# A change to a kernel

A Trainium2 kernel in raw Bass. Each change is traced through the code before it is run; then its result is given, and at the end why.

## The inputs

From the reference program:

~~~python
D_MODEL = 1024
BATCH = 1
SEQ = 512
DEPTH = 2
CHUNK = 64
Q_BLOCK = 128
PLE_DIM = 256
EPS = 1e-6
NEG_INF = -1e30
SGU_WIDTH = 512
SGU_GROUPS = 4
SGU_GROUP_DIM = SGU_WIDTH // SGU_GROUPS
SGU_BLOCK = 128
POOL_WINDOWS = (2, 4, 8, 16)
POOL_WIDTH = 512
POOL_GROUPS = len(POOL_WINDOWS)
POOL_GROUP_DIM = POOL_WIDTH // POOL_GROUPS
MLA_HEADS = 4
MLA_NOPE = 128
MLA_ROPE = 64
MLA_QK = MLA_NOPE + MLA_ROPE
MLA_V = 128
MLA_WIDTH = MLA_HEADS * MLA_V
MLA_Q_RANK = 256
MLA_KV_RANK = 128
ROPE_THETA = 10000.0
SB_HEADS = 4
SB_HEAD_DIM = 128
SB_WIDTH = SB_HEADS * SB_HEAD_DIM
N_BRANCH = 4
IN_SIZES = (SGU_WIDTH, SGU_WIDTH, SGU_WIDTH,
            POOL_WIDTH, POOL_WIDTH,
            MLA_Q_RANK, MLA_KV_RANK, MLA_ROPE, MLA_WIDTH,
            SB_WIDTH, SB_WIDTH, SB_WIDTH, SB_WIDTH,
            N_BRANCH * D_MODEL)
N_IN = sum(IN_SIZES)
kernel_name = 'hybrid_gated_parallel_streaming_block'
~~~

The reference program's inputs, by name, type and shape:

~~~text
x: float32 [1, 512, 1024]
p: float32 [2, 1, 512, 256]
positions: int32 [1, 512]
norm_g: float32 [2, 1024]
w_in: float32 [2, 1024, 9664]
ln_v_g: float32 [2, 512]
ln_v_b: float32 [2, 512]
sgu_w: float32 [2, 4, 128, 128]
sgu_b: float32 [2, 4, 128]
w_a_out: float32 [2, 512, 1024]
pool_w: float32 [2, 4, 128, 128]
pool_scale: float32 [2, 512]
w_b_out: float32 [2, 512, 1024]
cq_norm_g: float32 [2, 256]
w_uq: float32 [2, 256, 768]
ckv_norm_g: float32 [2, 128]
w_ukv: float32 [2, 128, 1024]
q_norm_g: float32 [2, 192]
k_norm_g: float32 [2, 192]
w_c_out: float32 [2, 512, 1024]
w_d_out: float32 [2, 512, 1024]
w_o: float32 [2, 1024, 1024]
w_ple: float32 [2, 256, 1024]
ple_norm_g: float32 [2, 1024]
w_ple_gate: float32 [2, 1024, 1024]
~~~

## The kernel

This version passes the check below. Parts that the changes do not touch are left out, as marked.

~~~python
from contextlib import ExitStack
import numpy as np
import concourse.bass as bass
from concourse import mybir
F32 = mybir.dt.float32
F32R = mybir.dt.float32r
BF16 = mybir.dt.bfloat16
I32 = mybir.dt.int32
ALU = mybir.AluOpType
ACT = mybir.ActivationFunctionType
AXIS_X = mybir.AxisListType.X
P = 128
D_MODEL, SEQ, DEPTH = 1024, 512, 2
KD = D_MODEL // P
TB = SEQ // P
G = 4
PLE = 256
ROPE = 64
HALF = ROPE // 2
QK = P + ROPE
EPS = 1e-6
NEG = -1e30
# ... lines 23 to 26 left out
LAT = 448
# ... lines 28 to 34 left out
RING = 4
# ... lines 36 to 57 left out
def columns(*parts):
    made, at = {}, 0
    for name, width in parts:
        made[name] = slice(at, at + width)
# ... lines 62 to 71 left out
ROW_AT = {3: 0, 2: 512, 0: 896, 1: 1024}
# ... lines 73 to 75 left out
MERGE_BANKS = (4, 5, 6, 0, 1, 2, 3, 7)
# ... lines 77 to 80 left out
ROUND = 12582912.0
def after(n):
    assert n >= 0
    return n + 1
class Steps:
    def __init__(self, done):
        self.done, self.n = done, 0
    def next(self):
        self.n += 1
        return self.n
def build(nc, x_in, p_in, pos_in, w_in, par_in, rows_in, const_in, out):
    ctx = ExitStack()
    with ctx:
        def sb(name, shape, dt=F32):
            return ctx.enter_context(nc.sbuf_tensor(name, shape, dt))
        K = 1024
        CH = 8 * P * 4
        ARENA = 85 * K
        WIDE = G * SEQ
# ... lines 100 to 104 left out
        w_hi_t = [sb(f"w_hi{s}", [P, 8, P], F32R) for s in range(RING)]
        ident = sb("ident", [P, P])
        ones = sb("ones", [P, P])
# ... lines 108 to 113 left out
        cs_tok = sb("cs_tok", [P, TB, 2, HALF])
# ... lines 115 to 120 left out
        gain_d = sb("gain_d", [P, 2 * ROPE])
        ring_at = (nc.sbuf_base + 127) // 128 * 128
        sb("arena", [P, (RING * CH + ARENA + 96) // 4])
        arena_at = ring_at + RING * CH
        def at(name, offset, shape, dt=F32, base=arena_at):
            return nc.alloc_sbuf_tensor_at(name, shape, dt, offset=base + offset)
# ... lines 127 to 133 stand in the diff
            assert o <= stop * K <= ARENA, (items, o)
            return made
        act_hi = at("act_hi", 0, [P, 2 * WIDE], F32R, act_at)
        act_lo = at("act_lo", 2 * WIDE * 4, [P, 2 * WIDE], F32R, act_at)
# ... lines 138 to 140 left out
        n_sq, n_acc, n_r = plan(24, 32, ("n_sq", [2, SEQ], F32), ("n_acc", [SEQ], F32), ("n_r", [SEQ], F32))
# ... lines 142 to 147 left out
        lat_t, krs, r_b, n_t, xh = plan(
            58, 79, ("lat_t", [TB, 3 * P], F32), ("krs", [TB, 2, HALF], F32), ("r_b", [SEQ], F32),
            ("n_t", [2, SEQ], F32), ("xh", [TB, SEQ], F32))
        (lat_sq,) = plan(71, 77, ("lat_sq", [TB, 3 * P], F32))
        near = plan(58, 64, ("pool_hi0", [SEQ], F32R), ("pool_lo0", [SEQ], F32R), ("pool_hi1", [SEQ], F32R))
        near += plan(69, 71, ("pool_lo1", [SEQ], F32R))
# ... lines 154 to 166 stand in the diff
            36, 60, *[(n, [PAIR, SEQ], F32R) for n in ("kn_hi", "kn_lo", "qn_hi", "qn_lo")],
            *[(n, [SEQ], F32R) for n in ("kr_hi", "kr_lo", "qr_hi", "qr_lo")])
        k_sq, q_sq = plan(36, 46, ("k_sq", [TB, PAIR, P], F32), ("q_sq", [TB, PAIR, QK], F32))
        k_tok, q_tok, k_rot, q_rot = plan(
            60, 72, ("k_tok", [TB, PAIR, P], F32), ("q_tok", [TB, PAIR, P], F32),
            ("k_rot", [TB, PAIR, 2, HALF], F32), ("q_rot", [TB, PAIR, 2, HALF], F32))
# ... lines 173 to 192 left out
        ps = ctx.enter_context(nc.psum_tensor("ps", [P, 8 * 512], F32))
        def bank(b, n=512):
            return ps[:, b * 512:b * 512 + n]
        def banks(b, n, width):
            return ps[:, b * 512:(b + n) * 512].rearrange("p (b c) -> p b c", b=n)[:, :, 0:width]
        def sem(name):
            return ctx.enter_context(nc.semaphore(name))
        def sems(names):
            return [sem(n) for n in names.split()]
        x_loaded = [sem(f"x_loaded{d}") for d in range(KD)]
        pos_loaded, par_loaded, const_loaded, rows_loaded, p_loaded, out_stored = sems(
            "pos_loaded par_loaded const_loaded rows_loaded p_loaded out_stored")
        first_hi_made, first_lo_made, last_half = sems("first_hi_made first_lo_made last_half")
        raw_loaded = [sem(f"raw_loaded{s}") for s in range(RING)]
# ... lines 207 to 214 stand in the diff
            "gain_diag gain_ready gain_taken windows_made h_scaled h_hi_made h_made")
        lat_squared, lat_var, lat_root, lat_scaled, lat_taken, lat_ready, lat_hi_made, lat_made = sems(
            "lat_squared lat_var lat_root lat_scaled lat_taken lat_ready lat_hi_made lat_made")
        ln_var, ln_root, ln_taken, ln_scaled, vn_hi_made, ln_made = sems(
            "ln_var ln_root ln_taken ln_scaled vn_hi_made ln_made")
        bx_hi_made, bx_made, v_ready, v_hi_made, v_made = sems("bx_hi_made bx_made v_ready v_hi_made v_made")
        w_ready, pool_hi_made, pool_made, p_ready, pooled, bz_tanh, b_made, b_hi_made, act_b_made = sems(
            "w_ready pool_hi_made pool_made p_ready pooled bz_tanh b_made b_hi_made act_b_made")
        mix_ready, mix_taken, krr_made = sems("mix_ready mix_taken krr_made")
        k_ready, k_squared, q_squared, q_taken, qk_var, qk_root, k_made, q_rotated = sems(
            "k_ready k_squared q_squared q_taken qk_var qk_root k_made q_rotated")
        t_ready, t_hi_made, t_made = sems("t_ready t_hi_made t_made")
        s_ready, s_max, exp_made, p_made, pt_ready, pt_hi_made, pt_made, oc_ready, oc_gated, oc_hi_made, act_c_made = sems(
            "s_ready s_max exp_made p_made pt_ready pt_hi_made pt_made oc_ready oc_gated oc_hi_made act_c_made")
        gb_tanh, yb_ready, yb_taken, cz_tanh, cz_taken = sems("gb_tanh yb_ready yb_taken cz_tanh cz_taken")
        dv_hi_made, dv_made, dq_made, dk_hi_made, dk_made = sems("dv_hi_made dv_made dq_made dk_hi_made dk_made")
        z_ready, z_masked, z_log, past_made, a_exp, at_ready, a_made, a_split, od_ready, od_gated, od_hi_made, act_d_made = sems(
            "z_ready z_masked z_log past_made a_exp at_ready a_made a_split od_ready od_gated od_hi_made act_d_made")
        az_tanh, az_taken, a_gated, a_hi_made, act_a_made, dz_tanh, dz_taken = sems(
            "az_tanh az_taken a_gated a_hi_made act_a_made dz_tanh dz_taken")
        g_tanh, y_ready, y_taken, m_done = sems("g_tanh y_ready y_taken m_done")
        x_moved, ple_hx_made, o_squared, o_summed, o_split, o_total, o_root, o_inv, p_split = sems(
            "x_moved ple_hx_made o_squared o_summed o_split o_total o_root o_inv p_split")
        e_ready, e_taken, gate_scaled, gate_tanh, x_made = sems("e_ready e_taken gate_scaled gate_tanh x_made")
        block = ctx.enter_context(nc.Block())
        def col(l, name, i=0):
            c = l * PARAMS + PC[name].start + i
            return par[:, c:c + 1]
# ... lines 243 to 247 left out
        def tile(t, i, n=SEQ):
            return t[:, i * n:(i + 1) * n]
        def number(l, name):
            return l * CHUNKS + AT[name]
# ... lines 252 to 254 left out
        def done(l, name):
            return slot_done[number(l, name) % RING]
        def low_made(c):
            if 0 < c < RING:
                return first_lo_made, after(c)
            return w_lo_made, after(c - (RING - 1) if c else 0)
# ... lines 261 to 300 left out
        loaded_at, so_far = {}, [0] * RING
# ... lines 302 to 307 left out
        def _(sync):
            def load(l, name):
# ... lines 310 to 312 left out
                for to, part in gathered(l, name):
                    sync.dma_start(to, part).then_inc(raw_loaded[c % RING], 16)
            def load_x(d):
                sync.dma_start(tile(x, d), x_in[:, d * SEQ:(d + 1) * SEQ]).then_inc(x_loaded[d], 16)
            load_x(0)
# ... lines 318 to 324 stand in the diff
                load(0, f"lat{i}")
                load_x(2 * i)
# ... lines 327 to 333 stand in the diff
                    if name == ROWS_BY:
                        if l:
                            sync.wait_ge(*end_of(l - 1, "wo7"))
                        sync.dma_start(rows[:], rows_in[l].partition_broadcast(P)).then_inc(rows_loaded, 16)
# ... lines 338 to 352 left out
        def _(pool):
            for l in range(DEPTH):
                for name in ORDER:
# ... lines 356 to 359 left out
                    pool.wait_ge(w_hi_made, after(c))
                    if c == 0:
                        pool.tensor_tensor(w_lo_t[0][:, 4:8, :], w_raw_t[0][:, 4:8, :],
                                           w_hi_t[0][:, 4:8, :].bitcast(F32), ALU.subtract).then_inc(w_lo_made, 1)
# ... lines 364 to 371 left out
                    if l == 0:
                        pool.wait_ge(consts_made, after(0))
# ... lines 374 to 379 left out
        def _(pe):
            def chunk(l, name):
                c = number(l, name)
                pe.wait_ge(*low_made(c))
                return w_hi_t[c % RING], w_lo_t[c % RING]
# ... lines 385 to 388 left out
            def project(l, name, b):
                w_hi, w_lo = chunk(l, name)
                for k in range(KD):
# ... lines 392 to 413 stand in the diff
                        s = slice(k * SEQ + t * P, k * SEQ + (t + 1) * P)
                        if l and k == 0 and name.startswith("lat"):
                            pe.wait_ge(x_moved, after((l - 1) * KD + 4 + t))
# ... lines 417 to 422 stand in the diff
                    pe.wait_ge(ones_made, after(0))
                else:
                    pe.wait_ge(gate_scaled, after(l * KD - 1))
                for t in range(TB):
                    last = pe.matmul(ps[:, 7 * 512 + t:7 * 512 + t + 1], tile(n_acc, t, P), ones[:, 0:1], start=True,
                                     stop=True)
                last.then_inc(n_total, 1)
            def rope_rows(l):
# ... lines 431 to 440 stand in the diff
                    pe.matmul(ps[:, 7 * 512:7 * 512 + P], ones[:], ones[:], start=True, stop=True)
            def windows(l, g, b):
                m = tile(window, g, BAND)
                o = b * 512
                ch = slice(g * P, (g + 1) * P)
                pe.matmul(ps[:, o + PAD:o + BAND], bx_hi[:, 0, ch], m[:, PAD:BAND], start=True, stop=False,
# ... lines 447 to 458 left out
            def pool_product(l, g, b):
                w_hi, w_lo = w_hi_t[number(l, "vp") % RING], w_lo_t[number(l, "vp") % RING]
                pe.wait_ge(pool_made, after(l * G + g))
                last = mm3(bank(b), w_hi[:, G + g, :], w_lo[:, G + g, :], pool_hi[g][:], pool_lo[g][:])
                last.then_inc(done(l, "vp") if g == G - 1 else p_ready, 1)
# ... lines 464 to 472 stand in the diff
                pe.wait_ge(n_diag, after(l))
                pe.wait_ge(lat_taken, after(l))
                pe.matmul(bank(0), ones_r[:], n_hi[:], start=True, stop=False)
                pe.matmul(bank(0), ones_r[:], n_lo[:], start=False, stop=True).then_inc(rb_ready, 1)
                project_rows(l, "av2", 2, hx_hi, hx_lo, 4)
# ... lines 478 to 492 left out
                w_hi, w_lo = chunk(l, "vp")
                pe.wait_ge(lat_made, after(l * 3))
                for t in range(TB):
                    pe.wait_ge(bx_made, after(l * TB + t))
                    mm3(bank(t), tile(ckvn_hi, t, P), tile(ckvn_lo, t, P), w_hi[:, 0:G, :],
                        w_lo[:, 0:G, :]).then_inc(v_ready, 1)
# ... lines 499 to 513 left out
                w_hi, w_lo = chunk(l, "mix")
                pe.wait_ge(ln_made, after(l * TB + TB - 1))
                for g, b in enumerate(MIX_BANKS):
# ... lines 517 to 521 left out
                    last.then_inc(mix_ready if g < G - 1 else done(l, "mix"), 1)
# ... lines 523 to 527 left out
            def branch_b(l, d, b, before, n):
# ... lines 529 to 537 left out
                last.then_inc(done(l, f"yb{d // 2}") if d % 2 else yb_ready, 1)
            def scores(n):
# ... lines 540 to 545 left out
                for b in (3, 2, 0, 1):
                    keys = (b + 1) * P
                    for q, k in ((qr_hi, kr_hi), (qr_hi, kr_lo), (qr_lo, kr_hi)):
                        for h in range(PAIR):
                            s = 3 * h * 512 + ROW_AT[b]
                            at_ = slice(h * ROPE, (h + 1) * ROPE)
# ... lines 552 to 564 left out
            def attend(n, head, b):
                pe.wait_ge(pt_made, after(n))
                at_ = (G + head) * SEQ
# ... lines 568 to 573 left out
            def pair_c(l, p):
                d, head, n, lp = 4 * p, PAIR * p, l * G + PAIR * p, l * 2 + p
                w_hi, w_lo = chunk(l, f"kq{p}")
# ... lines 577 to 737 left out
            def tail(l):
# ... lines 739 to 747 left out
                out_product(l, "wo0", 0, KD - 1, w0).then_inc(done(l, "wo0"), 1)
                out_product(l, "wo1", 1, KD - 1, w1).then_inc(done(l, "wo1"), 1)
                for d in range(2, KD):
# ... lines 751 to 755 left out
                    last.then_inc(done(l, f"wo{d}"), 1)
                pe.wait_ge(p_split, after(l))
                for d in range(KD):
                    if d % 4 == 0:
                        w_hi, w_lo = chunk(l, f"ple{d // 4}")
# ... lines 761 to 767 left out
                    last.then_inc(done(l, f"ple{d // 4}") if d % 4 == 3 else e_ready, 1)
# ... lines 769 to 772 left out
                for d in range(KD):
# ... lines 774 to 779 left out
                    if l + 1 == DEPTH and d == KD - 1:
                        w_hi, w_lo = chunk(l, f"gate{d}")
                        for u, b in enumerate((7, 3)):
# ... lines 783 to 786 left out
                            last.then_inc(done(l, f"gate{d}") if u else last_half, 1)
# ... lines 788 to 798 left out
        def _(act):
            made = [0]
            def weights_up_to(l, name, ahead=0):
                stop = min(number(l, name) + ahead + 1, DEPTH * CHUNKS)
                for c in range(made[0], stop):
                    s, n = c % RING, width(ORDER[c % CHUNKS])
                    act.wait_ge(raw_loaded[s], loaded_at[c])
                    act.activation(w_hi_t[s][:, 0:n, :], w_raw_t[s][:, 0:n, :], ACT.Copy).then_inc(w_hi_made, 1)
                made[0] = max(made[0], stop)
            def gained(l, d):
                act.activation(tile(act_hi, d), tile(x, d), ACT.Copy, scale=col(l, "norm", d)).then_inc(hx_hi_made, 1)
                if l or d > 1:
                    act.wait_ge(n_summed, after(l * KD + d - 2))
                act.activation(n_sq[:, d % 2, :], tile(x, d), ACT.Square).then_inc(n_squared, 1)
            act.dma_start(par[:], par_in).then_inc(par_loaded, 16)
            for to, part in gathered(0, "lat0"):
                act.dma_start(to, part).then_inc(raw_loaded[0], 16)
            act.wait_ge(par_loaded, 16)
            for d in range(KD):
                act.wait_ge(x_loaded[d], 16)
                if d:
                    gained(0, d)
# ... lines 821 to 827 stand in the diff
                if d in (1, 3, 5):
                    weights_up_to(0, f"lat{d // 2 + 1}")
            def front(l):
# ... lines 831 to 848 left out
                weights_up_to(l, "av3")
                act.wait_ge(*end_of(l, "av1"))
# ... lines 851 to 865 stand in the diff
                act.wait_ge(*end_of(l, "av3"))
                weights_up_to(l, "bx2")
# ... lines 868 to 871 left out
                def norm_high(t):
                    act.wait_ge(ln_scaled, after(l * TB + t))
                    act.activation(vn_hi[:, t, :], xh[:, t, :], ACT.Copy).then_inc(vn_hi_made, 1)
# ... lines 875 to 881 left out
                for t in range(TB):
                    act.activation(bx_hi[:, t, :], bank(t), ACT.Copy, scale=sm("r", t)).then_inc(bx_hi_made, 1)
                for u, (o, gain) in enumerate(((ckvn_hi[:], col(l, "ckv")), (cqn_hi[:, 0, :], col(l, "cq", 0)),
                                               (cqn_hi[:, 1, :], col(l, "cq", 1)))):
                    act.wait_ge(lat_ready, after(l * 3 + u))
                    act.activation(o, bank(4 + u), ACT.Copy, scale=gain).then_inc(lat_hi_made, 1)
# ... lines 888 to 894 left out
                for t in range(TB):
                    act.wait_ge(v_ready, after(l * TB + t))
                    act.activation(by_head(act_hi[:, WIDE:2 * WIDE], t), bank(t).rearrange("p (h c) -> p h c", h=G),
                                   ACT.Copy).then_inc(v_hi_made, 1)
                for g in range(G):
                    act.wait_ge(w_ready, after(l * G + (g if g < 2 else G - 1)))
                    act.activation(pool_hi[g][:], bank(WINDOW_BANKS[g]), ACT.Copy).then_inc(pool_hi_made, 1)
# ... lines 902 to 905 left out
                for g in range(G):
# ... lines 907 to 910 left out
                    act.activation(tile(pooled_t, g), bank(2 + g), ACT.Copy, scale=sm("pool_gain", g)).then_inc(
                        pooled, 1)
                def b_high(g):
                    act.wait_ge(b_made, after(l * G + g))
                    act.activation(tile(act_hi, g), bank(BZ_BANKS[g]), ACT.Copy).then_inc(b_hi_made, 1)
# ... lines 916 to 940 left out
            def keys_high(n, h):
                act.wait_ge(pt_ready, after(n))
                sc = 3 * h * 512
                for a, b in PIECES:
                    act.activation(pt_hi[:, a:b], ps[:, sc + a:sc + b], ACT.Copy).then_inc(pt_hi_made, 1)
# ... lines 946 to 950 left out
            def out_high(n, head, b):
                act.wait_ge(oc_gated, after(n))
                act.activation(tile(act_hi, G + head), bank(b), ACT.Copy).then_inc(oc_hi_made, 1)
# ... lines 954 to 1005 left out
            def heads_d(l):
                for i in range(4):
                    act.wait_ge(*end_of(l, f"dv{i}"))
                    if i == 3:
                        for t in range(TB):
                            act.activation(by_head(d_hi[:], t), bank(t).rearrange("p (h c) -> p h c", h=G),
                                           ACT.Copy).then_inc(dv_hi_made, 1)
# ... lines 1013 to 1018 left out
                for head in range(G):
                    n = l * G + head
                    magnitudes, exps = [], []
                    for k, (a, b) in enumerate(PIECES):
                        act.wait_ge(z_masked, after(n * 3 + k))
                        act.activation(z_s[:, a:b], ps[:, a:b], ACT.Abs).then_inc(act_step, 1)
                        magnitudes.append(own.next())
                    for (a, b), k in zip(PIECES, magnitudes):
                        act.wait_ge(act_step, k)
                        act.activation(z_s[:, a:b], z_s[:, a:b], ACT.Exp, scale=-1.0).then_inc(act_step, 1)
                        exps.append(own.next())
                    for (a, b), k in zip(PIECES, exps):
                        act.wait_ge(act_step, k)
# ... lines 1032 to 1046 left out
                    act.activation(tile(act_hi, head), bank(6), ACT.Copy).then_inc(a_hi_made, 1)
# ... lines 1048 to 1052 left out
                    for a, b in PIECES:
                        act.activation(s_hi[:, a:b], ps[:, a:b], ACT.Copy).then_inc(a_made, 1)
# ... lines 1055 to 1063 left out
                    act.activation(tile(d_hi, head), bank(3), ACT.Copy).then_inc(od_hi_made, 1)
# ... lines 1065 to 1081 left out
            def tail(l):
# ... lines 1083 to 1089 left out
                for d in range(KD):
# ... lines 1091 to 1094 left out
                    act.activation(e[:, d, :], bank(4 + d % 2), ACT.Copy).then_inc(e_taken, 1)
# ... lines 1096 to 1099 left out
                for d in range(KD + 1):
# ... lines 1101 to 1107 left out
                            act.activation(t, t, ACT.Tanh, scale=0.5).then_inc(gate_tanh, 1)
                    elif d < KD:
                        act.wait_ge(gate_scaled, after(n0 + d))
                        act.activation(o_t[:, d % 2, :], o_t[:, d % 2, :], ACT.Tanh, scale=0.5).then_inc(gate_tanh, 1)
                        weights_up_to(l, f"gate{d}", 3)
            own = Steps(act_step)
            own.next()
            for l in range(DEPTH):
                front(l)
                for p in range(G // PAIR):
                    pair_c(l, p)
                heads_d(l)
                merge(l)
                tail(l)
        @block.vector
        def _(dve):
            step = Steps(dve_step)
            def settle(op):
                op.then_inc(dve_step, 1)
                dve.wait_ge(dve_step, step.next())
            def low(o, src, hi_part):
                return dve.tensor_tensor(o, src, hi_part.bitcast(F32), ALU.subtract)
            def gained_low(o, src, gain, hi_part):
                return dve.scalar_tensor_tensor(o, src, gain, hi_part.bitcast(F32), ALU.mult, ALU.subtract)
            def gained(l, d):
                n = l * KD + d
                dve.wait_ge(hx_hi_made, after(n))
                gained_low(tile(act_lo, d), tile(x, d), col(l, "norm", d), tile(act_hi, d)).then_inc(hx_made, 1)
                dve.wait_ge(n_squared, after(n))
                if d == 0:
                    dve.tensor_copy(n_acc[:], n_sq[:, 0, :]).then_inc(n_summed, 1)
# ... lines 1139 to 1144 stand in the diff
                dve.tensor_copy(keep[:], c_st[:, CC["keep"]])
                settle(dve.tensor_tensor(mask_d[:], c_st[:, CC["mask_d"]], c_st[:, CC["ident"]], ALU.subtract))
                dve.tensor_scalar(mask_d[:], mask_d[:], -1.0, -NEG, ALU.add, ALU.mult).then_inc(consts_made, 1)
                dve.wait_ge(consts_made, after(0))
            def window_tables():
# ... lines 1150 to 1162 left out
                    dve.scalar_tensor_tensor(tile(window, g, BAND), band[:, g, :], 1.0 / (2 << g), e_pad[:], ALU.mult,
                                             ALU.subtract)
                settle(dve.tensor_tensor(edge[:], edge[:], over(e_pad[:, 0:PAD], [P, G, PAD], 1), ALU.subtract))
# ... lines 1166 to 1212 stand in the diff
                    n_var, 1)
                dve.wait_ge(n_var, after(l))
                dve.tensor_scalar(sm("eps_v"), sm("v"), EPS, None, ALU.mult)
# ... lines 1216 to 1229 stand in the diff
                dve.scalar_tensor_tensor(sm("lat_sum", TB, TB), sm("lat_sum", TB, TB), 1.0 / P, sm("eps_v"), ALU.mult,
                                         ALU.add).then_inc(lat_var, 1)
                dve.wait_ge(lat_root, after(l))
                settle(dve.reciprocal(sm("lat_inv"), sm("lat_root")))
                lat = banks(0, TB, LAT)
                dve.tensor_tensor(lat_t[:, :, 0:2 * P], lat[:, :, 0:2 * P], over(sm("lat_inv", 0, TB), [P, TB, 2 * P], 2),
                                  ALU.mult)
                dve.tensor_tensor(lat_t[:, :, 2 * P:3 * P], lat[:, :, 2 * P:3 * P],
                                  over(sm("lat_inv", TB, TB), [P, TB, P], 2), ALU.mult)
                dve.tensor_tensor(krs[:].rearrange("p t a c -> p t (a c)"), lat[:, :, 3 * P:LAT],
                                  over(sm("r"), [P, TB, ROPE], 2), ALU.mult).then_inc(lat_taken, 1)
                dve.wait_ge(lat_taken, after(l))
                flat = krs[:].rearrange("p t a c -> p (t a c)")
# ... lines 1243 to 1250 stand in the diff
                        if k > 1:
                            dve.wait_ge(h_made, after(l * KD + k - 2))
                        dve.scalar_tensor_tensor(n_t[:, k % 2, :], tile(x, k), col(l, "norm", k), r_b[:], ALU.mult,
                                                 ALU.mult).then_inc(h_scaled, 1)
                    if k:
                        dve.wait_ge(h_hi_made, after(l * KD + k - 1))
# ... lines 1257 to 1265 stand in the diff
                dve.wait_ge(*end_of(l, "av3"))
                for t in range(TB):
# ... lines 1268 to 1273 left out
                dve.tensor_tensor(sm("ln_root"), mv[:, :, 1], sm("eps_v"), ALU.add).then_inc(ln_var, 1)
# ... lines 1275 to 1281 left out
                def norm_scaled(t):
                    settle(dve.tensor_tensor(xh[:, t, :], xh[:, t, :], rows[:, 0, :], ALU.mult))
                    dve.tensor_tensor(xh[:, t, :], xh[:, t, :], rows[:, 1, :], ALU.add).then_inc(ln_scaled, 1)
# ... lines 1285 to 1293 left out
                for t in range(TB):
                    dve.wait_ge(bx_hi_made, after(l * TB + t))
                    gained_low(bx_lo[:, t, :], bank(t), sm("r", t), bx_hi[:, t, :]).then_inc(bx_made, 1)
                for u, (o, h, gain) in enumerate((
                        (ckvn_lo[:], ckvn_hi[:], col(l, "ckv")),
                        (cqn_lo[:, 0, :], cqn_hi[:, 0, :], col(l, "cq", 0)),
                        (cqn_lo[:, 1, :], cqn_hi[:, 1, :], col(l, "cq", 1)))):
                    dve.wait_ge(lat_hi_made, after(l * 3 + u))
# ... lines 1302 to 1307 stand in the diff
                    dve.tensor_tensor(q_cos[:], over(cos, full, 2), over(gain_row[:, 0], full, 1), ALU.mult)
                    dve.tensor_tensor(q_sin[:, :, 0, :], sin, over(gain_row[:, 0, 0], part, 1), ALU.mult)
                    dve.scalar_tensor_tensor(q_sin[:, :, 1, :], sin, -1.0, over(gain_row[:, 0, 1], part, 1), ALU.mult,
                                             ALU.mult)
                    settle(dve.tensor_tensor(krs[:], krs[:], over(gain_row[:, 1], full, 1), ALU.mult))
                    dve.tensor_tensor(krr[:], krs[:], over(cos, full, 2), ALU.mult)
                    dve.tensor_tensor(k_swap[:, :, 1, :], krs[:, :, 0, :], sin, ALU.mult)
                    settle(dve.scalar_tensor_tensor(k_swap[:, :, 0, :], krs[:, :, 1, :], -1.0, sin, ALU.mult, ALU.mult))
                    dve.tensor_tensor(krr[:], krr[:], k_swap[:], ALU.add).then_inc(krr_made, 1)
# ... lines 1317 to 1325 left out
                def b_low(g):
                    dve.wait_ge(b_hi_made, after(l * G + g))
                    low(tile(act_lo, g), bank(BZ_BANKS[g]), tile(act_hi, g)).then_inc(act_b_made, 1)
                for t in range(TB):
                    dve.wait_ge(v_hi_made, after(l * TB + t))
                    low(by_head(act_lo[:, WIDE:2 * WIDE], t), bank(t).rearrange("p (h c) -> p h c", h=G),
                        by_head(act_hi[:, WIDE:2 * WIDE], t)).then_inc(v_made, 1)
# ... lines 1333 to 1349 left out
                for g, b in enumerate(MIX_BANKS):
# ... lines 1351 to 1354 left out
                    dve.tensor_tensor(mix_t[:, g, :].rearrange("p (t s) -> p t s", t=TB),
                                      bank(b).rearrange("p (t s) -> p t s", t=TB),
                                      over(rows[:, 2, g * P:(g + 1) * P], [P, TB, P], 1), ALU.add).then_inc(mix_taken, 1)
# ... lines 1358 to 1360 left out
            def branch_b(l, d, b):
# ... lines 1362 to 1366 left out
                dve.scalar_tensor_tensor(merged[:, d, :], th_b[:, d % 2, :], 1.0, bank(b), ALU.add, ALU.mult).then_inc(
# ... lines 1368 to 1396 left out
            def gate_c(n, b):
                dve.wait_ge(cz_tanh, after(n))
                dve.scalar_tensor_tensor(sz_c[:], sz_c[:], 1.0, bank(b), ALU.add, ALU.mult).then_inc(cz_taken, 1)
                dve.wait_ge(cz_taken, after(n))
            def branch_c(n, head, b):
# ... lines 1402 to 1404 left out
                low(tile(act_lo, G + head), bank(b), tile(act_hi, G + head)).then_inc(act_c_made, 1)
# ... lines 1406 to 1468 left out
            def heads_d(l):
# ... lines 1470 to 1475 left out
                for head in range(G):
                    n = l * G + head
                    for k, blocks in enumerate(GROUPS):
                        dve.wait_ge(z_ready, after(n * 3 + k))
                        for b in blocks:
                            own = ps[:, ROW_AT[b] + b * P:ROW_AT[b] + (b + 1) * P]
# ... lines 1482 to 1515 left out
            def merge(l):
# ... lines 1517 to 1522 left out
                for i in range(KD // 2):
                    at_ = [MERGE_BANKS[(12 * i + u) % 8] for u in range(12)]
# ... lines 1525 to 1647 left out
    return np.stack([np.stack(c, 1) for c in chunks])
def constants():
    row, col = np.arange(P)[:, None], np.arange(P)[None, :]
# ... lines 1651 to 1653 left out
    freq = (np.float32(10000.0) ** (-np.arange(half, dtype=np.float32) / np.float32(half))).astype(np.float32)
    parts = dict(
        ident=(row == col), ones=np.ones((P, P)), negtri=-1.0 * (row >= col), neg_i=NEG * (row == col),
# ... lines 1657 to 1660 left out
        freq=np.concatenate([freq, freq, np.zeros(P - ROPE, np.float32)])[:, None])
    return np.concatenate([np.asarray(parts[k], np.float32) for k in CC], 1)
# ... lines 1663 to 1690 left out
~~~

## The check

Each version is built for the chip and then run in the instruction-level simulator with its race detector on. The run must end, and the outputs must be finite and agree with the reference within bounds. A version can fail by a data race, a semaphore race, a deadlock, NaN or inf, wrong values, a read of memory that it has not written, or a refusal by the build. The simulator fills memory that was never written with NaN and refuses most reads of bytes that still belong to an earlier tile.

## Change 1, to the kernel above

~~~diff
--- before.py
+++ after.py
@@ -127,7 +127,7 @@
         w_raw_t = [at(f"w_raw{s}", s * CH, [P, 8, P], F32, ring_at) for s in range(RING)]
         w_lo_t = [at(f"w_lo{s}", s * CH, [P, 8, P], F32R, ring_at) for s in range(RING)]
         def plan(start, stop, *items):
-            made, o = [], start * K
+            made, o = [], int(start * K)
             for name, shape, dt in items:
                 made.append(at(name, o, [P, *shape], dt))
                 o += -(-int(np.prod(shape)) * 4 // 32) * 32
@@ -154,13 +154,12 @@
         far = plan(0, 8, *[(f"pool_{part}{g}", [SEQ], F32R) for g in (2, 3) for part in ("hi", "lo")])
         pool_hi, pool_lo = near[0::2] + far[0::2], near[1::2] + far[1::2]
         (krr,) = plan(83, 84, ("krr", [TB, 2, HALF], F32))
-        pos_i, ang, turns, freq = plan(0, 7, ("pos_i", [SEQ], I32), ("ang", [SEQ], F32), ("turns", [SEQ], F32),
-                                       ("freq", [G + 1], F32))
+        pos_i, pos_f, freq = plan(22, 23, ("pos_i", [TB], I32), ("pos_f", [TB], F32), ("freq", [G + 1], F32))
+        ang, turns, freq_b = plan(22.5, 24, ("ang", [TB, HALF], F32), ("turns", [TB, HALF], F32), ("freq_b", [P], F32))
         c_st, e_pad, u_pad, edge = plan(
             16, 22, ("c_st", [CONSTS], F32), ("e_pad", [BAND], F32), ("u_pad", [PAD + BAND], F32),
             ("edge", [G, PAD], F32))
         (band,) = plan(79, 82, ("band", [G, BAND], F32))
-        (cs_t,) = plan(22, 24, ("cs_t", [SEQ], F32))
         (merged,) = plan(0, 16, ("merged", [KD, SEQ], F32))
         (mix_t,) = plan(16, 24, ("mix_t", [G, SEQ], F32))
         kn_hi, kn_lo, qn_hi, qn_lo, kr_hi, kr_lo, qr_hi, qr_lo = plan(
@@ -207,8 +206,8 @@
         slot_done = [sem(f"slot_done{s}") for s in range(RING)]
         w_hi_made, w_lo_made, mix_lo_made, mix_hi_kept = sems("w_hi_made w_lo_made mix_lo_made mix_hi_kept")
         dve_step, act_step = sems("dve_step act_step")
-        ones_made, consts_made, rope_args, rope_sines, cs_ready, cs_taken = sems(
-            "ones_made consts_made rope_args rope_sines cs_ready cs_taken")
+        ones_made, consts_made, rope_args, rope_sines, freq_made, freq_ready = sems(
+            "ones_made consts_made rope_args rope_sines freq_made freq_ready")
         hx_hi_made, hx_made, n_squared, n_summed, n_total, n_var, n_root, n_diag, rb_ready, rb_made = sems(
             "hx_hi_made hx_made n_squared n_summed n_total n_var n_root n_diag rb_ready rb_made")
         gain_diag, gain_ready, gain_taken, windows_made, h_scaled, h_hi_made, h_made = sems(
@@ -318,7 +317,7 @@
             sync.wait_ge(par_loaded, 16)
             load_x(1)
             load(0, "lat1")
-            sync.wait_ge(n_squared, after(0))
+            sync.wait_ge(hx_hi_made, after(0))
             load_x(2)
             load_x(3)
             for i in range(2, 4):
@@ -327,7 +326,9 @@
                 load_x(2 * i + 1)
             load(0, "av0")
             sync.dma_start(freq[:], const_in[:, CC["inv_win"].start:CONSTS]).then_inc(pos_loaded, 16)
-            sync.dma_start(pos_i[:], pos_in.partition_broadcast(P)).then_inc(pos_loaded, 16)
+            for t in range(TB):
+                sync.dma_start(pos_i[:, t:t + 1], pos_in[t * P:(t + 1) * P].rearrange("(p u) -> p u", u=1)).then_inc(
+                    pos_loaded, 16)
             sync.dma_start(c_st[:], const_in).then_inc(const_loaded, 16)
             for l in range(DEPTH):
                 for name in ORDER:
@@ -392,22 +393,12 @@
                     last = mm3(bank(b), w_hi[:, k, :], w_lo[:, k, :], tile(h_hi, k), tile(h_lo, k), k == 0,
                                k == KD - 1)
                 last.then_inc(done(l, name), 1)
-            def project_rows(l, name, i, hi, lo, b, n=SEQ, between=None):
-                if number(l, name):
-                    w_hi, w_lo = chunk(l, name)
-                else:
-                    w_hi, w_lo = w_hi_t[0], w_lo_t[0]
+            def project_rows(l, name, i, hi, lo, b, n=SEQ):
+                w_hi, w_lo = chunk(l, name)
                 v_hi = w_hi[:].rearrange("p (k s) c -> p k (s c)", k=2)
                 v_lo = w_lo[:].rearrange("p (k s) c -> p k (s c)", k=2)
                 for u in range(2):
                     k = 2 * i + u
-                    if u and between:
-                        between(l)
-                    if number(l, name) == 0:
-                        if u:
-                            pe.wait_ge(*low_made(0))
-                        else:
-                            pe.wait_ge(first_lo_made, after(0))
                     if name.startswith("lat"):
                         pe.wait_ge(hx_made, after(l * KD + k))
                     for t in range(TB):
@@ -417,6 +408,33 @@
                         last = mm3(bank(b + t, n), hi[:, s], lo[:, s], v_hi[:, u, 0:n], v_lo[:, u, 0:n], k == 0,
                                    k == KD - 1)
                 last.then_inc(done(l, name), 1)
+            def first_rows(c):
+                w_hi, w_lo = w_hi_t[c], w_lo_t[c]
+                v_hi = w_hi[:].rearrange("p (k s) c -> p k (s c)", k=2)
+                v_lo = w_lo[:].rearrange("p (k s) c -> p k (s c)", k=2)
+                for u in range(2):
+                    k = 2 * c + u
+                    if c == 3 and u:
+                        norm_sums(0)
+                    at_ = [slice(k * SEQ + t * P, k * SEQ + (t + 1) * P) for t in range(TB)]
+                    pe.wait_ge(hx_hi_made, after(k))
+                    if c == 0 and u == 0:
+                        pe.wait_ge(first_hi_made, after(0))
+                    else:
+                        pe.wait_ge(w_hi_made, after(c))
+                    for t in range(TB):
+                        pe.matmul(bank(t, LAT), act_hi[:, at_[t]], v_hi[:, u, 0:LAT], start=k == 0, stop=False)
+                    if c == 0 and u == 0:
+                        pe.wait_ge(first_lo_made, after(0))
+                    else:
+                        pe.wait_ge(*low_made(c))
+                    for t in range(TB):
+                        pe.matmul(bank(t, LAT), act_hi[:, at_[t]], v_lo[:, u, 0:LAT], start=False, stop=False)
+                    pe.wait_ge(hx_made, after(k))
+                    for t in range(TB):
+                        last = pe.matmul(bank(t, LAT), act_lo[:, at_[t]], v_hi[:, u, 0:LAT], start=False,
+                                         stop=k == KD - 1)
+                last.then_inc(done(0, f"lat{c}"), 1)
             def norm_sums(l):
                 pe.wait_ge(n_summed, after(l * KD + KD - 1))
                 if l == 0:
@@ -431,10 +449,8 @@
                 pe.wait_ge(gain_diag, after(l))
                 pe.matmul(bank(2, P), ones[:], gain_d[:], start=True, stop=True).then_inc(gain_ready, 1)
                 if l == 0:
-                    pe.wait_ge(rope_sines, after(0))
-                    for t in range(TB):
-                        last = pe.transpose(ps[:, 512 + t * P:512 + (t + 1) * P], tile(cs_t, t, P), ident[:])
-                    last.then_inc(cs_ready, 1)
+                    pe.wait_ge(freq_made, after(0))
+                    pe.transpose(bank(1, P), freq_b[:], ident[:]).then_inc(freq_ready, 1)
             def wake():
                 pe.wait_ge(ones_made, after(0))
                 for _ in range(18):
@@ -464,9 +480,12 @@
             def front(l):
                 hx_hi, hx_lo = act_hi, act_lo
                 for i in range(4):
-                    if i == 3 and l:
+                    if l == 0:
+                        first_rows(i)
+                        continue
+                    if i == 3:
                         norm_sums(l)
-                    project_rows(l, f"lat{i}", i, hx_hi, hx_lo, 0, LAT, norm_sums if i == 3 and l == 0 else None)
+                    project_rows(l, f"lat{i}", i, hx_hi, hx_lo, 0, LAT)
                 pe.wait_ge(n_var, after(l))
                 project_rows(l, "av0", 0, hx_hi, hx_lo, 4)
                 project_rows(l, "av1", 1, hx_hi, hx_lo, 4)
@@ -821,7 +840,6 @@
                 else:
                     act.activation(tile(act_hi, 0), tile(x, 0), ACT.Copy, scale=col(0, "norm", 0)).then_inc(hx_hi_made, 1)
                     act.wait_ge(raw_loaded[0], loaded_at[0])
-                    act.activation(w_hi_t[0][:, 0:4, :], w_raw_t[0][:, 0:4, :], ACT.Copy).then_inc(first_hi_made, 1)
                     act.activation(w_hi_t[0][:, 4:8, :], w_raw_t[0][:, 4:8, :], ACT.Copy).then_inc(w_hi_made, 1)
                     made[0] = 1
                     act.activation(n_sq[:, 0, :], tile(x, 0), ACT.Square).then_inc(n_squared, 1)
@@ -851,15 +869,13 @@
                 weights_up_to(l, "bx0")
                 act.wait_ge(rb_ready, after(l))
                 act.activation(r_b[:], bank(0), ACT.Copy).then_inc(rb_made, 1)
-                if l == 0:
-                    act.wait_ge(rope_args, after(0))
-                    act.activation(cs_t[:], turns[:], ACT.Sin).then_inc(act_step, 1)
-                    act.wait_ge(act_step, 1)
-                    act.activation(cs_t[HALF:ROPE, :], ang[HALF:ROPE, :], ACT.Sin).then_inc(rope_sines, 1)
-                    act.wait_ge(rope_sines, after(0))
                 for k in range(KD):
                     act.wait_ge(h_scaled, after(l * KD + k))
                     act.activation(tile(h_hi, k), n_t[:, k % 2, :], ACT.Copy).then_inc(h_hi_made, 1)
+                    if k == 4 and l == 0:
+                        act.wait_ge(rope_args, after(0))
+                        act.activation(cs_tok[:, :, 0, :], turns[:], ACT.Sin)
+                        act.activation(cs_tok[:, :, 1, :], ang[:], ACT.Sin).then_inc(rope_sines, 1)
                     if k == 3:
                         act.wait_ge(*end_of(l, "av2"))
                         weights_up_to(l, "bx1")
@@ -1139,6 +1155,8 @@
                 else:
                     dve.wait_ge(n_summed, after(n - 1))
                     dve.tensor_tensor(n_acc[:], n_acc[:], n_sq[:, d % 2, :], ALU.add).then_inc(n_summed, 1)
+            def over(t, shape, axis):
+                return t.unsqueeze(axis).broadcast_to(shape)
             def constants_taken():
                 dve.wait_ge(const_loaded, 16)
                 dve.tensor_copy(ident[:], c_st[:, CC["ident"]])
@@ -1166,47 +1184,39 @@
                 flat = edge[:].rearrange("p g c -> p (g c)")
                 settle(dve.tensor_copy(edge_hi[:], flat))
                 low(edge_lo[:], flat, edge_hi[:]).then_inc(windows_made, 1)
-            def rope_turns():
-                dve.wait_ge(pos_loaded, 32)
-                settle(dve.tensor_copy(turns[:], pos_i[:]))
-                settle(dve.tensor_scalar(ang[:], turns[:], freq[:, G:G + 1], None, ALU.mult))
-                settle(dve.tensor_scalar(turns[:], ang[:], float(1 / (2 * np.pi)), None, ALU.mult))
-                settle(dve.tensor_scalar(turns[:], turns[:], ROUND, None, ALU.add))
+            def rope_angles():
+                settle(dve.tensor_copy(pos_f[:], pos_i[:]))
+                dve.wait_ge(freq_ready, after(0))
+                full = [P, TB, HALF]
+                settle(dve.tensor_tensor(ang[:], over(pos_f[:], full, 2), over(bank(1, HALF), full, 1), ALU.mult))
+                settle(dve.tensor_scalar(turns[:], ang[:], float(1 / (2 * np.pi)), ROUND, ALU.mult, ALU.add))
                 settle(dve.tensor_scalar(turns[:], turns[:], ROUND, None, ALU.subtract))
-            def rope_rest():
                 for part in TWO_PI:
                     settle(dve.scalar_tensor_tensor(ang[:], turns[:], -part, ang[:], ALU.mult, ALU.add))
-            def rope_arguments():
                 settle(dve.tensor_scalar(ang[:], ang[:], PI_IN, -PI_IN, ALU.min, ALU.max))
-                settle(dve.tensor_scalar(turns[:], ang[:], -1.0, None, ALU.mult))
-                settle(dve.tensor_tensor(turns[:], turns[:], ang[:], ALU.max))
+                settle(dve.scalar_tensor_tensor(turns[:], ang[:], -1.0, ang[:], ALU.mult, ALU.max))
                 dve.tensor_scalar(turns[:], turns[:], -1.0, float(np.pi / 2), ALU.mult, ALU.add).then_inc(rope_args, 1)
             dve.memset(eps[:], EPS)
             dve.memset(ones[:], 1.0).then_inc(ones_made, 1)
             dve.wait_ge(ones_made, after(0))
             dve.tensor_copy(ones_r[:], ones[:])
-            dve.wait_ge(par_loaded, 16)
-            dve.wait_ge(hx_hi_made, after(0))
-            gained_low(tile(act_lo, 0), tile(x, 0), col(0, "norm", 0), tile(act_hi, 0)).then_inc(hx_made, 1)
+            dve.wait_ge(raw_loaded[0], loaded_at[0])
+            dve.tensor_copy(w_hi_t[0][:, 0:4, :], w_raw_t[0][:, 0:4, :]).then_inc(first_hi_made, 1)
             dve.wait_ge(first_hi_made, after(0))
             low(w_lo_t[0][:, 0:4, :], w_raw_t[0][:, 0:4, :], w_hi_t[0][:, 0:4, :]).then_inc(first_lo_made, 1)
-            dve.wait_ge(n_squared, after(0))
-            dve.tensor_copy(n_acc[:], n_sq[:, 0, :]).then_inc(n_summed, 1)
-            for d in range(1, KD):
-                if d % 2 == 0:
+            dve.wait_ge(par_loaded, 16)
+            for d in range(KD):
+                if d and d % 2 == 0:
                     i = d // 2
                     dve.wait_ge(w_hi_made, after(i))
                     low(w_lo_t[i][:], w_raw_t[i][:], w_hi_t[i][:]).then_inc(first_lo_made, 1)
                 gained(0, d)
-            rope_turns()
             def gain_rows(l):
                 dve.tensor_scalar(gain_d[:, 0:ROPE], ident[:, 0:ROPE], col(l, "qr"), None, ALU.mult)
                 dve.tensor_scalar(gain_d[:, ROPE:P], ident[:, 0:ROPE], col(l, "kr"), None, ALU.mult).then_inc(
                     gain_diag, 1)
                 dve.tensor_scalar(sm("pool_gain"), par[:, l * PARAMS + PC["pool"].start:l * PARAMS + PC["pool"].stop],
                                   0.5, None, ALU.mult)
-            def over(t, shape, axis):
-                return t.unsqueeze(axis).broadcast_to(shape)
             def front(l):
                 dve.wait_ge(n_total, after(l))
                 dve.tensor_scalar(sm("v"), ps[:, 7 * 512:7 * 512 + TB], 1.0 / D_MODEL, EPS, ALU.mult, ALU.add).then_inc(
@@ -1216,14 +1226,14 @@
                 if l == 0:
                     constants_taken()
                     gain_rows(0)
+                    dve.wait_ge(pos_loaded, 16 * (TB + 1))
+                    dve.tensor_scalar(freq_b[:], ones[:], freq[:, G:G + 1], None, ALU.mult).then_inc(freq_made, 1)
                 dve.wait_ge(n_root, after(l))
                 settle(dve.reciprocal(sm("r"), sm("root")))
                 settle(dve.tensor_tensor(n_r[:].rearrange("p (t s) -> p t s", t=TB), over(ident[:], [P, TB, P], 1),
                                          over(sm("r"), [P, TB, P], 2), ALU.mult))
                 settle(dve.tensor_copy(n_hi[:], n_r[:]))
                 low(n_lo[:], n_r[:], n_hi[:]).then_inc(n_diag, 1)
-                if l == 0:
-                    rope_rest()
                 dve.wait_ge(lat_squared, after(l))
                 dve.scalar_tensor_tensor(sm("lat_sum", 0, TB), sm("lat_sum", 0, TB), 1.0 / (2 * P), sm("eps_v"),
                                          ALU.mult, ALU.add)
@@ -1243,8 +1253,6 @@
                 settle(dve.tensor_tensor(n_t[:, 0, 0:TB * ROPE], flat, flat, ALU.mult))
                 settle(dve.tensor_reduce(sm("kr_sum"), n_t[:, 0, 0:TB * ROPE].rearrange("p (t c) -> p t c", t=TB),
                                          AXIS_X, ALU.add))
-                if l == 0:
-                    rope_arguments()
                 dve.wait_ge(rb_made, after(l))
                 for k in range(KD + 1):
                     if k < KD:
@@ -1257,9 +1265,7 @@
                         low(tile(h_lo, k - 1), n_t[:, (k - 1) % 2, :], tile(h_hi, k - 1)).then_inc(h_made, 1)
                     if k == 3:
                         if l == 0:
-                            dve.wait_ge(cs_ready, after(0))
-                            dve.tensor_copy(cs_tok[:].rearrange("p t a c -> p t (a c)"),
-                                            bank(1).rearrange("p (t c) -> p t c", t=TB)[:, :, 0:ROPE])
+                            rope_angles()
                         dve.wait_ge(gain_ready, after(l))
                         dve.tensor_copy(gain_row[:].rearrange("p q a c -> p (q a c)"), bank(2, P)).then_inc(
                             gain_taken, 1)
@@ -1302,6 +1308,8 @@
                     gained_low(o, bank(4 + u), gain, h).then_inc(lat_made, 1)
                 def rope_tables():
                     dve.wait_ge(h_made, after(l * KD + KD - 1))
+                    if l == 0:
+                        dve.wait_ge(rope_sines, after(0))
                     cos = cs_tok[:, :, 0, :]
                     sin = cs_tok[:, :, 1, :]
                     full, part = [P, TB, 2, HALF], [P, TB, HALF]
~~~

### Trace

1. Hunks in order.
 - `plan` takes a fractional start.
 - `pos_i`, `pos_f`, `freq` move to 22K; `ang`, `turns`, `freq_b` go to 22.5K; `cs_t` is gone.
 - `cs_ready`, `cs_taken` become `freq_made`, `freq_ready`.
 - Sync paces on `hx_hi_made` and loads `pos_i` by four column DMAs.
 - PE: `project_rows` is simplified, `first_rows` added (banks 0 to 3), and `rope_rows` makes one transpose into bank 1. `front` calls these.
 - ACT loses the first-half `w_hi` copy and the old Sin block, which carried an `act_step` increment and wait. Two Sin activations into `cs_tok` appear at k == 4.
 - DVE: `over` moves up; `rope_angles` replaces three functions; DVE makes the first half of `w_hi_t[0]`; `freq_b` is made in `front`; `rope_tables` waits on `rope_sines`.

2. Space. The first plan holds 16, 16 and 20 bytes, each padded to 32: 96 bytes from 22528, ending at 22624. The second starts at int(22.5*1024) = 23040 and holds three items of 512 bytes, ending at 24576 = 24*K exactly. The assertion `o <= stop * K` holds, and `n_sq` starts at 24K. The two plans do not overlap. `mix_t` (16K to 24K) comes later, in the mix phase. Other overlays lie in lines left out.

3. Positions. Is the wait complete? One freq DMA and four column DMAs each add 16, total 80, and `dve.wait_ge(pos_loaded, 16 * (TB + 1))` waits for 80. The full count means all five landed, as the Trainium skill's DMA page requires of a shared semaphore. Column t, partition p receives position t*128+p, which is the token layout of `cs_tok`. Closed.

4. Frequency row. `freq_b[p, j] = freq[p]`; the transpose gives `bank(1)[i, j] = freq[j]`, and columns 0 to 31 are the 32 frequencies. Writer DVE, `freq_made`, PE, `freq_ready`, DVE reader: chained. `rope_angles` has one PSUM input and one SBUF input, which the PSUM page permits. PE had waited on `lat_taken` before bank 0 was reused in `front`, and bank 1 was written by the same function before. After the read, DVE issues the `gain_taken` increment only once the settled chain is over. Closed.

5. Values. `turns` is rounded through ROUND, then `ang` is reduced and clipped. The fused `(ang * -1) max ang` is |ang|, and pi/2 minus it gives a cosine under Sin. Slot 0 of `cs_tok` gets cosine and slot 1 sine, as the removed code had them. The reader in `rope_tables` waits on `rope_sines`, attached to the second Sin on a strict FIFO engine.

6. Does k == 4 form a cycle? DVE runs `rope_angles` at k == 3, incrementing `rope_args`, then goes on to scale k = 4. ACT takes k = 4 and only then waits on `rope_args`. PE's transpose needs `freq_made`, issued by DVE before `n_diag`. No cycle here.

7. First weights. DVE copies 0:4 after `raw_loaded[0]`, increments `first_hi_made`, then writes the low part in place over the raw bytes. ACT takes 4:8 with `w_hi_made`; Pool takes the low part of 4:8 after `w_hi_made`. The halves are disjoint. `first_lo_made` reaches 1, 2, 3, 4 for chunks 0 to 3 (d = 2, 4, 6 for the last three), and `low_made(c)` asks c+1. Closed.

8. `first_rows`. For k = 0 the first pass has `start=True` in banks 0 to 3, one group per bank; all later ones accumulate. For k = 3 (c = 1, u = 1) the waits are `hx_hi_made` 4, `w_hi_made` 2, `first_lo_made` 2 and `hx_made` 4, all reachable. For k = 7, `norm_sums(0)` waits `n_summed` 8, which ACT and DVE supply without PE. `stop` falls on the last pass. The increment of `done` is on the last matmul of each chunk. Closed.

9. Sync's change from `n_squared` to `hx_hi_made` still counts one ACT increment; `load_x(2)` writes a different slice of `x` from those read then.

10. The removed ACT block takes waits and an increment with it. The old lines were `act.activation(cs_t[:], turns[:], ACT.Sin).then_inc(act_step, 1)` and `act.wait_ge(act_step, 1)`: a hard-coded value 1, so that Sin was the first `act_step` increment. Who else counted it? Before the layer loop stand `own = Steps(act_step)` and `own.next()`. That bare `next()` sets `own.n = 1` with no instruction attached: it accounts for the Sin. No hunk touches it, for the hunks jump from the ACT front to the DVE section. The new Sin activations increment only `rope_sines`.

11. So is the count one too high? Taking head 0 with `own` at its starting value (other paired uses shift both sides alike): three pieces, since the waits use `n * 3 + k`. The three Abs raise the semaphore to 1, 2, 3, but `own.next()` records 2, 3, 4. The Exp loop waits 2 (met by the second Abs) and issues Exp 1, bringing 4; waits 3, Exp 2 brings 5; waits 4, met by Exp 1, and Exp 3 brings 6. The recorded numbers for the Exps are 5, 6, 7.

12. The third loop, `for (a, b), k in zip(PIECES, exps)`, does `act.wait_ge(act_step, k)`. Values 5 and 6 are met. Value 7 needs an increment beyond the six issued. Its body is left out; the name `z_log` among the semaphores, raised for DVE, suggests the log step signals there rather than on `act_step`. Then 7 is never reached: ACT is in order and stands at the wait, and no other printed instruction raises `act_step`. Even if the body did count on `act_step`, any later wait on the engine's own newest step would meet the same shortfall.

13. Weighing. The rewritten front holds up: the new PSUM read, halves and token layout are each ordered. The certain fault is the stale `own.next()`, one increment short for the rest of the run, independent of schedule. Wrong values or a race are not met earlier, because the shifted waits are only stricter. The expected outcome is that ACT stops in `heads_d` of layer 0, or at an earlier own-step wait in unprinted lines, and DVE and PE then stall behind it.

Verdict before the run: it deadlocks (chance of passing: 4 in 100).

### Result

The version deadlocked.

~~~text
DeadlockException: Deadlock detected!
simulate(): machine quiescent with 56 timeline(s) still parked — deadlock:
  core 0 I-10638: parked on SemWait { wait: SyncWait { sync_type: semaphore, id: 219, ant_name: Some("z_log"), wait_mode: sem_ge_imm, wait_value: Some(3), wait_reg: None }, receive_overhead_ns: 7 }
  core 0 I-2908: parked on SemWait { wait: SyncWait { sync_type: semaphore, id: 221, ant_name: Some("a_exp"), wait_mode: sem_ge_imm, wait_value: Some(3), wait_reg: None }, receive_overhead_ns: 29 }
[cut]
~~~

## Trying a fix

Steps 10 to 12 found it. The message's waits for `z_log` 3 and `a_exp` 3 match the third piece of head 0, whose ACT wait on `act_step` asks for 7 after six increments. The bare `own.next()` must go with the Sin it counted.

~~~diff
--- before.py
+++ after.py
@@ -1128,5 +1128,4 @@
                         weights_up_to(l, f"gate{d}", 3)
             own = Steps(act_step)
-            own.next()
             for l in range(DEPTH):
                 front(l)
~~~

The Abs steps now record 1, 2, 3 and the Exps 4, 5, 6, so each wait asks for an increment already issued. No new instruction or space is added. The risk is a fault in the later half that the deadlock hid, or another fixed `act_step` number in left-out lines. The rewritten front had already run as far as `heads_d`, though its values were not yet compared, so a pass is likely. Chance of passing: 88 in 100.

The patched version passed the check.

The pass confirms that the bare `own.next()` was the fault and that the values agree with the reference; the patched version was not run on a chip. The patch cures the fault and gives up no overlap and no part of the change. The first try guessed at left-out lines: that earlier `own` steps are paired, that the third loop raises no `act_step`, and that `a_exp` counts pieces as `z_log` does.

## Why change 1 failed

The deciding rule comes from the code: a `wait_ge` passes only when its semaphore has reached the value it names, so a recorded step must stand for an increment that is really issued. Before the change, the first Sin supplied the increment that the bare call counted. The same unsatisfiable wait would hang a chip (not run); the Trainium skill's page on debugging hangs lists this cause.

The trace in hindsight. Steps 10 and 11 decided it: the uncounted `own.next()` and the recorded 5, 6, 7 against six increments. The recount gives the same numbers.

Step 12 rested on left-out lines when it guessed from the name `z_log` that the log step signals there. The message supports that, but which engine waits is not printed. Step 4 rested on left-out lines too, for the call of `rope_rows` is not printed. Step 7 is loose for chunk 0: `low_made(0)` asks for 1 as stated, but of `w_lo_made`, which Pool raises, and not of `first_lo_made`. Step 11 also assumed that earlier uses of `own` are paired. Step 13 left open "an earlier own-step wait in unprinted lines"; the result points to head 0's third log piece instead. The other doubts, on space, `pos_loaded`, bank 1 and the first weights, met no complaint, and the patched version keeps that code.

To carry over. When a change deletes an instruction that increments a semaphore, find every software counter and every fixed wait value for that semaphore, bare `next()` calls far from the deleted lines included, and recount the first wait on the newest recorded value.
